# A change to a kernel

A Trainium2 kernel in raw Bass. Each change is traced through the code before it is run; then its result is given, and at the end why.

## The inputs

From the reference program:

~~~python
D_MODEL = 2048
BATCH = 1
SEQ = 256
DEPTH = 1
DEC_BATCH = 8
DEC_SEQ = 8
PAST_LEN = 2048
PAGE_SIZE = 128
HEAD_DIM = 128
H_FOX = 8
DIL_PAIRS = ((128, 1), (512, 4), (2048, 16))
N_GROUPS = 3
H_PER_GROUP = 4
H_DIL = N_GROUPS * H_PER_GROUP
N_BUCKETS = 32
MAX_DISTANCE = 2048
D_FF = -(-(8 * D_MODEL) // (3 * 256)) * 256
D_FOX = H_FOX * HEAD_DIM
D_DIL = H_DIL * HEAD_DIM
D_DIL_OUT = H_PER_GROUP * HEAD_DIM
IN_SPLITS = (D_FOX, 2 * D_FOX, 3 * D_FOX, 3 * D_FOX + H_FOX, 3 * D_FOX + H_FOX + D_DIL, 3 * D_FOX + H_FOX + 2 * D_DIL)
D_IN = 3 * D_FOX + H_FOX + 3 * D_DIL
Q_BLOCK = 128
ATTN_SCALE = HEAD_DIM ** -0.5
RMS_EPS = 1e-6
NEG_INF = -1e30
FORGET_BIAS_INIT = 7.0
kernel_name = 'fox_dilated_hybrid_step'
~~~

The reference program's inputs, by name, type and shape:

~~~text
x_prompt: float32 [1, 256, 2048]
x_sample: float32 [8, 8, 2048]
cache_fox_k: float32 [1, 160, 128, 8, 128]
cache_fox_v: float32 [1, 160, 128, 8, 128]
cache_fox_logf: float32 [1, 160, 128, 8]
page_table: int32 [8, 16]
cache_win1_k: float32 [1, 8, 128, 4, 128]
cache_win1_v: float32 [1, 8, 128, 4, 128]
cache_win2_k: float32 [1, 8, 512, 4, 128]
cache_win2_v: float32 [1, 8, 512, 4, 128]
cache_win3_k: float32 [1, 8, 2048, 4, 128]
cache_win3_v: float32 [1, 8, 2048, 4, 128]
rel_bias_table: float32 [32, 12]
norm_pre_mix: float32 [1, 2048]
norm_post_mix: float32 [1, 2048]
norm_pre_ffn: float32 [1, 2048]
norm_post_ffn: float32 [1, 2048]
w_in: float32 [1, 2048, 7688]
b_forget: float32 [1, 8]
w_gate: float32 [1, 2048, 4096]
b_gate: float32 [1, 4096]
w_o_fox: float32 [1, 1024, 2048]
w_o_dil: float32 [1, 512, 2048]
w_out: float32 [1, 2048, 2048]
w_gate_up: float32 [1, 2048, 11264]
w_down: float32 [1, 5632, 2048]
~~~

## The kernel

This version passes the check below. Parts that the changes do not touch are left out, as marked.

~~~python
from contextlib import ExitStack
import numpy as np
import concourse.bass as bass
from concourse import mybir
F32 = mybir.dt.float32
F32R = mybir.dt.float32r
U32 = mybir.dt.uint32
I32 = mybir.dt.int32
ALU = mybir.AluOpType
ACT = mybir.ActivationFunctionType
AX = mybir.AxisListType.X
P = 128
DM = 2048
KT = DM // P
SEQ, DB, DT = 256, 8, 8
NS = DB * DT
T = SEQ + NS
HD = 128
HF, HG, NG = 8, 4, 3
# ... lines 20 to 25 left out
NPG = PAST // PAGE
DIL = ((128, 1), (512, 4), (2048, 16))
SCALE = HD ** -0.5
# ... lines 29 to 34 left out
U_DQ, U_DK, U_DV = 24, 36, 48
U_GATE = 60
# ... lines 37 to 41 left out
C_ID, C_REV, C_UP, C_LOW, C_CAUSAL, C_UPB, C_TRI, C_SEL, C_HSEL, C_MSK, C_SELX, C_END = 0, 128, 256, 384, 512, 640, 704, 832, 864, 1120, 1128, 1256
# ... lines 43 to 47 left out
def shape_consts():
# ... lines 49 to 60 left out
    head, part, query = np.arange(P) // 32, np.arange(P) % 32 // DT, np.arange(P) % DT
# ... lines 62 to 102 left out
def build(nc, I, O, scratch):
    with ExitStack() as ctx:
# ... lines 105 to 109 left out
        def sb(name, shape, dt, offset):
            size = int(np.prod(shape[1:])) * 4
            assert offset + size <= 229368, name
            at[name] = (offset, offset + size)
            return nc.alloc_sbuf_tensor_at(name, shape, dt, offset=offset)
# ... lines 115 to 121 left out
        ident = sb("ident", [P, P], F32, C0)
        ones = sb("ones", [P, P], F32, C0 + 512)
        cols = sb("cols", [P, 96], F32, C0 + 1024)
        stat = sb("stat", [P, 16], F32, C0 + 1408)
# ... lines 126 to 128 left out
        o32 = sb("o32", [P, HF + HG, T], F32, M0 + 20480)
# ... lines 130 to 134 left out
        Y0 = X0 + 24576 + 12288
# ... lines 136 to 151 left out
        k_stage = sb("k_stage", [P, 2, 3, 256], F32, Y0)
        v_stage = sb("v_stage", [P, 2, T], F32, Y0 + 6144)
        lf = sb("lf", [P, 3, 8], F32, Y0 + 8704)
        lfw = sb("lfw", [P, 8, 24], F32, Y0 + 8800)
        wf = sb("wf", [P, KT, 8], F32, Y0 + 9568)
# ... lines 157 to 164 stand in the diff
        f_pr = sb("f_pr", [P, 384], F32, M0 + 48128)
        f_pt = sb("f_pt", [P, 384], F32, M0 + 49664)
# ... lines 167 to 172 stand in the diff
        kS2 = sb("kS2", [P, 2, 1024], F32, B0 + 57344)
        vnf = sb("vnf", [DT, HF * HD], F32, M0 + 10240)
        kraw = sb("kraw", [P, KRING, 1024], F32, M0 + 35840)
# ... lines 176 to 178 left out
        fe = [sb("fe0", [P, 512 + DT], F32, B0 + 69632), sb("fe1", [P, 512 + DT], F32, Y0 + 12800)]
# ... lines 180 to 182 left out
        dm = sb("dm", [P, 10], F32, M0 + 69440)
# ... lines 184 to 186 left out
        qb = sb("qb", [P, HF, 4, 32], F32, Y0 + 8704)
        tab = sb("tab", [1, P], I32, Y0 + 14880)
        fnb = sb("fnb", [P, 2, NS], F32, Y0 + 15392)
        selx = sb("selx", [P, P], F32, Y0 + 15904)
        sel = sb("sel", [P, 32], F32, Y0 + 16416)
        fm = sb("fm", [P, 2, 26], F32, Y0 + 16544)
        gst = sb("gst", [P, 2, T], F32, Y0 + 6144)
        gl = sb("gl", [P, 4, 2, T], F32, M0 + 35840)
# ... lines 195 to 200 stand in the diff
        od = sb("od", [P, 256], F32, X0 + 35136)
        vnd = sb("vnd", [DT, HDIL * HD], F32, Y0)
        qd = sb("qd", [P, 13 * 32 + 8], F32, Y0 + 8704)
        ds_ = sb("ds_", [P, NG * P + NG * DT], F32, Y0 + 10400)
        pnd = sb("pnd", [DT, 2, 96], F32, Y0 + 12032)
# ... lines 206 to 237 left out
        ps = ctx.enter_context(nc.psum_tensor("ps", [P, 8, 512], F32))
# ... lines 239 to 249 left out
        wf_h, wf_l, f_mm, lf_z, lf_exp, lf_ok, out_lf = [sem(x) for x in (
# ... lines 251 to 260 left out
        pa_s, pa_m, pa_e, pa_p, pa_t, pa_c, pa_o = [sem(f"pa_{x}") for x in "smeptco"]
        pd_c, pd_free = sem("pd_c"), sem("pd_free")
        pd_h = [sem("pd_h0"), sem("pd_h1")]
        pd_s, pd_m, pd_e, pd_p, pd_t, pd_pc, pd_o = [sem(f"pd_{x}") for x in ("s", "m", "e", "p", "t", "pc", "o")]
        tab_ld, lfp_ld, lft_t, lft_ok, tot_ok, suf_mm, fbx_mm, fbx_ok, fb_st = [sem(x) for x in (
# ... lines 266 to 290 left out
        fb1 = nc.dram_tensor("scratch_fb1", (DB, 4, 4, 2, NPG, 32), F32, kind="Internal").ap()
        fbn = nc.dram_tensor("scratch_fbn", (DB, NPG, HF, P), F32, kind="Internal").ap()
        fbd = nc.dram_tensor("scratch_fb", (DB, 16, DT, 1024), F32, kind="Internal").ap()
# ... lines 294 to 369 left out
        def head_piece(g, after):
            e, off = divmod(g - HEAD_AT, 24)
            return e if off == after and 0 <= e < 2 else None
# ... lines 373 to 375 left out
        def wait_pos(eng, s, value):
            if not isinstance(value, int) or value > 0:
                eng.wait_ge(s, value)
# ... lines 379 to 408 left out
        def _(sp):
# ... lines 410 to 435 left out
            for p in range(U_O // 2):
                if p < U_DQ // 2:
                    w, c = w_in, 256 * p
                elif p < U_GATE // 2:
                    hp, kind, g, _ = pair_of(2 * p)
# ... lines 441 to 487 left out
        def _(pool):
            consts = I["shape_consts"]
# ... lines 490 to 511 left out
            pool.dma_start(hsel[:].rearrange("h e n -> h (e n)"), consts[0:HF, C_HSEL:C_HSEL + 2 * P]).then_inc(tab_ld, 16)
            pool.dma_start(msk[:], consts[:, C_MSK:C_MSK + DT]).then_inc(tab_ld, 16)
            pool.dma_start(sel[:], consts[:, C_SEL:C_SEL + 32]).then_inc(tab_ld, 16)
# ... lines 515 to 530 left out
            pool.indirect_dma_start(lfp[:], None, I["cache_fox_logf"][0].rearrange("n t h -> n (t h)"),
                                    bass.IndirectOffsetOnAxis(ap=tcol[:, 0:1], axis=0)).then_inc(lfp_ld, 16)
# ... lines 533 to 542 left out
            pool.dma_start(fbn.rearrange("b g h t -> (b g) (h t)"), fbx[:].rearrange("p h t -> p (h t)")).then_inc(fb_st, 16)
# ... lines 544 to 550 left out
            def store_dil_keys(hp, g):
                s = (4 + NG * hp + g) % 2
                pool.wait_ge(nat_ev, 2 * HF + 12 * hp + 2 * g + 2)
                kd = O[f"win{g + 1}_k_prompt"][0, 0].rearrange("(t p) h d -> p t (h d)", p=P)[:, :, 256 * hp:256 * hp + 256]
                rows = k_stage[:, s, 2 - kd.shape[1]:2, :]
                pool.dma_start(kd, rows).then_inc(k_out[s], 16)
                pool.dma_start(scratch["kd"][:, 512 * g + 256 * hp:512 * g + 256 * hp + 256],
                               k_stage[0:NS, s, 2, :]).then_inc(k_out[s], 16)
            def store_dil_values(hp):
                pool.wait_ge(nat_ev, 2 * HF + 12 * hp + 12)
                for g in range(NG):
                    vd = O[f"win{g + 1}_v_prompt"][0, 0].rearrange("(t p) h d -> p t (h d)", p=P)[:, :, 256 * hp:256 * hp + 256]
                    pool.dma_start(vd, dV[hp][:, 2 - vd.shape[1]:2, 2 * g:2 * g + 2, :].rearrange("p t h d -> p t (h d)")).then_inc(v_out, 16)
            def load_hankel(h):
                pool.dma_start(d_hs[h // 2][:, h % 2], scratch["hankel"][h]).then_inc(pd_h[h % 2], 16)
# ... lines 566 to 585 left out
                pool.dma_start(kraw[:, n % KRING, 0:src.shape[1]], src).then_inc(k_ld[n % KRING], 16)
            pool.wait_ge(fb_st, 16)
            for b in range(DB):
# ... lines 589 to 606 stand in the diff
            pool.wait_ge(pd_free, 2)
            for n in range(KRING):
                load_keys(n)
# ... lines 610 to 618 left out
            def load_bias(b, half):
# ... lines 620 to 624 left out
                rows = fbd[b].rearrange("r i (e n) -> (r i) e n", e=2)[:, :, 256 * half:256 * half + 256]
# ... lines 626 to 631 left out
                wait_pos(pool, nv_d, b)
                pool.dma_start(vnd[:], scratch["vd"][DT * b:DT * b + DT, :]).then_inc(vn_ld, 16)
            def load_head_bias(e, g):
# ... lines 635 to 644 stand in the diff
                pool.wait_ge(v_out, 16 * 9)
                pool.memset(pg[:].rearrange("p e n -> p (e n)"), 0.0)
                pool.memset(drel[:], 0.0).then_inc(drel_z, 1)
# ... lines 648 to 693 left out
            def load_gates(i, k):
                pool.wait_ge(acc_free, i * 4 + (U_O + k - 1))
                pool.dma_start(gl[:, k], halves[bass.ds(i * 4 + k, 1)].rearrange("e p o t -> p (e o) t")).then_inc(g_ld[k], 16)
# ... lines 697 to 704 left out
            for e in range(1, KT - 1):
                pool.wait_ge(sq_done, e + 1)
                wait_pos(pool, sq_added, e - 1)
                pool.tensor_tensor(ssum[:], ssum[:], osq[:, e % 2, :], ALU.add).then_inc(sq_added, 1)
            pool.wait_ge(xT_ld, 16)
            def first_residual(q):
# ... lines 711 to 714 left out
                part = slice(4 * q, 4 * q + 4)
                pool.tensor_tensor(xT[:, part, :], xT[:, part, :], unroot[:].unsqueeze(1).broadcast_to([P, 4, T]), ALU.mult).then_inc(res_p, 1)
                pool.wait_ge(res_p, q + 1)
                pool.dma_start(scratch["x1T"][part].rearrange("k p t -> p k t"), xT[:, part, :]).then_inc(x1_st, 16)
# ... lines 719 to 727 left out
            def copy_windows(b, quarters=0, residuals=0):
                for m, (g, x, n, rows) in enumerate(pieces):
                    unit = m * 18 // len(pieces)
                    if m % 3 == 1 and m // 3 < quarters:
                        part = slice(4 * (m // 3), 4 * (m // 3) + 4)
# ... lines 733 to 754 left out
        def _(pe):
# ... lines 756 to 829 left out
            def decode_setup(u):
# ... lines 831 to 844 left out
                elif u == 3:
# ... lines 846 to 851 left out
                    mm.then_inc(f_mm, 1)
# ... lines 853 to 858 left out
                elif u == 6:
# ... lines 860 to 863 left out
                    pe.matmul(ps[0:8, 6, P:SEQ], lf[:, 1, :], upper[:], start=False, stop=True).then_inc(pa_cum, 1)
# ... lines 865 to 886 left out
            def fox_prompt(t):
                h = fox_head(t, 0)
                if h is not None:
                    pe.wait_ge(acc_free, U_FV + 2)
                    pe.wait_ge(fbx_ok, 1)
# ... lines 892 to 899 stand in the diff
                    for j in range(3):
                        mm = pe.transpose(ps[:, 5, P * j:P * j + P], f_pr[:, P * j:P * j + P], ident[:])
                    mm.then_inc(pa_t, 1)
# ... lines 903 to 909 left out
            def dil_prompt(t):
                h, stage = dil_piece(t)
                if h is None:
# ... lines 913 to 924 stand in the diff
                    for g in range(NG):
                        for j in range(3):
                            mm = pe.transpose(ps[:, 4 + g, P * j:P * j + P], d_prs[hp][:, g, P * j:P * j + P], ident[:])
                    mm.then_inc(pd_t, 1)
                elif stage == 5:
                    pe.wait_ge(pd_pc, h + 1)
                    pe.wait_ge(nat_ev, 2 * HF + 12 * hp + 12)
                    wait_pos(pe, pd_free, h)
# ... lines 933 to 936 left out
                    mm.then_inc(pd_o, 1)
# ... lines 938 to 964 left out
            def transposes(b, s):
                n = N_FOX + wide(b, s)
                pe.wait_ge(k_ld[n % KRING], loads_before(n, KRING))
                if n == N_FOX:
                    pe.wait_ge(pd_free, HG)
# ... lines 970 to 978 left out
            def turn_queries(b):
                if b == 0:
                    pe.wait_ge(pa_free, HF)
                    pe.wait_ge(pd_free, 2)
# ... lines 983 to 1010 left out
            def turn_top(b):
# ... lines 1012 to 1014 left out
                pe.transpose(ps[0:2, 5, 0:P], fm[:, b % 2, 18:20], ident[:]).then_inc(red_tr, 1)
            def spread_top(b):
                pe.wait_ge(red_ok, 5 * b + 2)
# ... lines 1018 to 1024 stand in the diff
                else:
                    pe.wait_ge(pf_ev, 5 * b + r - 1)
                for k in range(4):
                    s = 4 * r + k
                    for e in range(2):
                        c = 64 * k + 32 * e
                        for q in range(4):
                            mm = pe.matmul(ps[32 * q:32 * q + 32, 6 + b % 2 if r % 2 else 5, c:c + 32], fe[e][:, 32 * s:32 * s + 32], selx[:, 32 * q:32 * q + 32],
# ... lines 1033 to 1039 left out
            def turn_sum(b):
                pe.wait_ge(pf_ev, 5 * b + 5)
                pe.transpose(ps[0:2, 5, 0:P], fm[:, b % 2, 22:24], ident[:]).then_inc(red_tr, 1)
# ... lines 1043 to 1135 left out
            def turn_dil_out(b):
# ... lines 1137 to 1140 left out
                for e in range(2):
                    mm = pe.matmul(ps[:, 4, 400 + 16 * e:416 + 16 * e], od[:, P * e:P * e + P], sel[:, 16 * e:16 * e + 16],
                                   start=True, stop=True, **mmx)
# ... lines 1144 to 1149 stand in the diff
                    pe.wait_ge(nat_ev, 2 * NQ)
                elif g == 0:
                    pe.wait_ge(pd_pc, 2 + 3)
                else:
# ... lines 1154 to 1160 stand in the diff
                    pe.wait_ge(pd_pc, 2 + 3 * e + 1)
                for j in range(3):
                    mm = pe.transpose(ps[:, 2 + g % 2, P * j:P * j + P], dp[:, g, P * j:P * j + P], ident[:])
                mm.then_inc(pd_t, 1)
            def head_values(e):
                pe.wait_ge(pd_pc, 2 + 3 * e + 3)
                for g in range(NG):
                    v = dV[1][:, :, 2 * g + e, :]
                    pe.matmul(ps[:, 3, 0:SEQ], v[:, 0, :], dp[:, g, 0:SEQ], start=(g == 0), stop=False, **mmx)
                    mm = pe.matmul(ps[:, 3, P:SEQ], v[:, 1, :], dp[:, g, SEQ:384], start=False, stop=(g == NG - 1), **mmx)
                mm.then_inc(pd_o, 1)
# ... lines 1172 to 1354 left out
        def _(act):
            ahead = [0, 0]
            def split_hi(slot, pslot, landed, kt=KT):
                act.wait_ge(raw_ld[pslot], landed + ahead[pslot])
                act.activation(w_hi[:, slot, 0:kt, :], raw[:, pslot, 0:kt, P * slot:P * slot + P], ACT.Copy).then_inc(hi_done, 1)
# ... lines 1360 to 1372 left out
            for t in range(3):
                rows = P if t < 2 else NS
                act.wait_ge(in_x[t], 16)
                act.activation(junk[t][0:rows, :], x_nat[0:rows, t, :], ACT.Square, accum_out=stat[0:rows, 8 + t:9 + t]).then_inc(x_sq, 1)
                act.wait_ge(x_tr, 4 * t + 2)
                act.activation(xT0[:, 4:8, t * P:t * P + rows], ps[:, 1, 0:4 * rows].rearrange("p (k r) -> p k r", k=4),
                               ACT.Copy).then_inc(x_eva, 1)
            act.wait_ge(rms_d, 1)
            act.activation(stat[:, 8:11], stat[:, 8:11], ACT.Sqrt).then_inc(rms_a, 1)
            def first_high(q):
                act.wait_ge(nrm_ready, q + 1)
                act.activation(act_hi[:, 4 * q:4 * q + 4, :], ntmp[:, q % 2], ACT.Copy).then_inc(nrm_hi, 1)
# ... lines 1385 to 1389 left out
            def nat_rows(u):
# ... lines 1391 to 1394 left out
                else:
                    hp, kind, g, e = pair_of(u)
                    to_k, panel, v_all, h, hs = kind == 1, 4 + NG * hp + g, dV[hp], 2 * g + e, HF + HG * g + 2 * hp + e
                act.wait_ge(nat_t, kvn + 3)
                if to_k:
                    slot = panel % 2
                    if c == 0:
                        wait_pos(act, k_out[slot], 32 * (panel // 2))
                    act.activation(k_stage[:, slot, 0:2, P * c:P * c + P], tiles, ACT.Copy)
                    act.activation(k_stage[0:NS, slot, 2, P * c:P * c + P], ps[0:NS, 2 + c, SEQ:384], ACT.Copy).then_inc(nat_ev, 1)
                else:
                    act.activation(v_all[:, :, h, :], tiles, ACT.Copy)
                    act.activation(sV[:, hs, :], ps[0:NS, 2 + c, SEQ:384], ACT.Copy).then_inc(nat_ev, 1)
            def fox_prompt(t):
# ... lines 1409 to 1416 stand in the diff
                    act.activation(f_pt[:], ps[:, 5, 0:384], ACT.Copy).then_inc(pa_c, 1)
            def dil_prompt(t):
                h, stage = dil_piece(t)
# ... lines 1420 to 1427 stand in the diff
                    act.activation(d_pts[h // 2][:], ps[:, 4:4 + NG, 0:384], ACT.Copy).then_inc(pd_pc, 1)
            act.wait_ge(xT_spill, 16)
            def gate_out(u):
                act.wait_ge(unit_done, (u | 1) + 1 if u < U_O - 2 else u + 1)
                wait_pos(act, g_st[u % 2], 16 * ((u - U_GATE) // 2))
                act.activation(gst[:, u % 2, :], ps[:, u % 2, 0:T], ACT.Sigmoid,
                               bias=cols[:, 64 + u - U_GATE:65 + u - U_GATE]).then_inc(acc_free, 1)
            def gate_split(u, late):
# ... lines 1436 to 1439 left out
                act.activation(w_hi[:, u % 2, ks, :], raw[:, 0, ks, P * (u % 2):P * (u % 2) + P], ACT.Copy).then_inc(hi_done if late else g_half, 1)
            def pair_split(u, late):
# ... lines 1442 to 1445 left out
                act.activation(w_hi[:, :, ks, :].rearrange("p u k c -> p k u c"), raw[:, 0, quarter_at(u // 2, 2 * (u % 2) + late), :].rearrange("p k (u c) -> p k u c", u=2),
                               ACT.Copy).then_inc(hi_done if late else g_half, 1)
# ... lines 1448 to 1459 left out
            for u in range(U_DEC):
# ... lines 1461 to 1466 left out
                if u == 1:
                    act.wait_ge(in_lf, 80)
                    act.activation(wf_hi[:], wf[:], ACT.Copy).then_inc(wf_h, 1)
                if u == 4:
                    act.wait_ge(lf_z, 1)
                    act.activation(lfw[:, 2, :], lfw[:, 1, :], ACT.Exp, scale=-1.0).then_inc(lf_exp, 1)
                fox_prompt(2 * u + 1)
                dil_prompt(2 * u + 1)
            def keys_a(b, s):
# ... lines 1476 to 1482 left out
                act.activation(kT[:, s // 2 % 2, 0:4, P * (s % 2):P * (s % 2) + P], ps[:, 2, :].rearrange("p (h t) -> p h t", h=4),
                               ACT.Copy).then_inc(ke_a, 1)
            def fox_exp(b, part):
# ... lines 1486 to 1489 left out
                act.activation(fe[part][:], fs[:, part, :], ACT.Exp, bias=m[:, 20 + part:21 + part],
                               accum_out=m[:, 22 + part:23 + part]).then_inc(f_exp, 1)
            def fox_probs(b, r):
# ... lines 1493 to 1495 left out
                act.activation(pt[:, 4 * r:4 * r + 4, :].rearrange("p s c -> p (s c)"), ps[:, 6 + b % 2 if r % 2 else 5, 0:256], ACT.Copy).then_inc(pf_ev, 1)
            def fox_new_probs(b):
                act.wait_ge(pf_tr, 5 * b + 5)
                act.activation(pnf[:, b % 2, :], ps[0:DT, 5, 0:64], ACT.Copy).then_inc(pf_ev, 1)
            def dil_exp(b):
                act.wait_ge(d_max, b + 1)
                act.activation(ds_[:], ds_[:], ACT.Exp, bias=dm[:, 0:1], accum_out=dm[:, 1:2]).then_inc(d_exp, 1)
            def dil_probs(b):
# ... lines 1504 to 1509 left out
                act.activation(strided(pg, at_ + 32, [[33, 4], [DT, HG], [4, 2]]), cols_of_g(1).rearrange("p h (r c) -> p c h r", r=2), ACT.Copy)
                act.activation(strided(pg, at_ + 160, [[33, DT], [DT, HG]]), cols_of_g(2).rearrange("p h c -> p c h"), ACT.Copy).then_inc(pd_ev, 1)
            def dil_new_probs(b):
                act.wait_ge(pd_tr, 2 * b + 2)
                new = ps[0:DT, 4, 0:NG * P].rearrange("p (g h c) -> p g h c", g=NG, h=HG)[:, :, :, 0:DT]
                act.activation(pnd[:, b % 2, :].rearrange("p (g h c) -> p g h c", g=NG, h=HG), new, ACT.Copy).then_inc(pd_ev, 1)
            def dil_values_out(b):
                act.wait_ge(nv_d, b + 1)
                if b:
# ... lines 1519 to 1532 stand in the diff
                e = head_piece(g, 15)
                if e is not None:
                    head_probs(e, 0)
                    head_probs(e, 1)
                e = head_piece(g, 16)
                if e is not None:
                    head_probs(e, 2)
            def last_gate():
# ... lines 1541 to 1543 left out
                act.activation(o_hi[:, :, SEQ:T], o32[:, :, SEQ:T], ACT.Copy).then_inc(os_h, 1)
# ... lines 1545 to 1547 left out
            def prompt_hi(c):
                if c == 0:
                    act.wait_ge(sc_done, N_FOX // 2 + N_DIL)
                    act.wait_ge(pd_free, HG)
                act.activation(o_hi[:, 4 * c:4 * c + 4, 0:SEQ], o32[:, 4 * c:4 * c + 4, 0:SEQ], ACT.Copy).then_inc(os_h, 1)
# ... lines 1553 to 1594 left out
            act.activation(rstd[:], ps[:, 7, 0:T], ACT.Sqrt, bias=stat[:, 14:15], scale=1.0 / DM).then_inc(rms_a, 1)
# ... lines 1596 to 1605 left out
            act.activation(xsum[:], ps[:, 6, 0:T], ACT.Copy).then_inc(x1_sum, 1)
# ... lines 1607 to 1669 left out
        def _(dve):
            ch = Tally(vchain)
            def link(ins):
                ch.inc(ins)
                ch.wait(dve)
# ... lines 1675 to 1699 left out
            dve.memset(stat[:, 14:15], EPS).then_inc(cols_ok, 1)
            dve.wait_ge(x_sq, 3)
            dve.tensor_scalar(stat[:, 8:11], stat[:, 8:11], 1.0 / DM, EPS, ALU.mult, ALU.add).then_inc(rms_d, 1)
            dve.wait_ge(rms_a, 1)
            link(dve.reciprocal(stat[:, 11:14], stat[:, 8:11]))
            for t in range(3):
                dve.tensor_scalar(diag[:, t, :], ident[:], stat[:, 11 + t:12 + t], None, ALU.mult).then_inc(x_dg, 1)
# ... lines 1707 to 1734 left out
            def forget_logs():
# ... lines 1736 to 1741 left out
                dve.scalar_tensor_tensor(out=a, in0=z, scalar=-1.0, in1=z, op0=ALU.mult, op1=ALU.max).then_inc(lf_z, 1)
# ... lines 1743 to 1751 left out
                link(dve.tensor_scalar(z, z, 0.0, None, ALU.min))
                dve.scalar_tensor_tensor(out=lf[:].rearrange("p t h -> p (t h)"), in0=p, scalar=-2.0, in1=z,
                                         op0=ALU.mult, op1=ALU.add).then_inc(lf_ok, 1)
            def take_unit(u):
                out = ps[:, u % 2, 0:T]
                if u < U_DQ:
                    kind, h = divmod(u, HF)
                    t_all, slot, hs = foxT, HF * kind + h, h
                else:
# ... lines 1761 to 1770 stand in the diff
                if kind == 1:
                    dve.tensor_copy(t_all[:, slot, :], out[:, 0:SEQ])
                    dve.tensor_copy(sT[:, NQ + hs, :], out[:, SEQ:T])
                dve.tensor_copy(v_stage[:, u % 2, :], out).then_inc(acc_free, 1)
            def decode_setup(u):
# ... lines 1776 to 1787 left out
                elif u == 3:
                    dve.wait_ge(f_mm, 1)
                    dve.tensor_copy(lfT[:], ps[0:8, 6, 0:T]).then_inc(lfT_ok, 1)
                elif u == 4:
                    forget_logs()
                elif u == 6:
                    dve.wait_ge(rvec_st, 16 * NG)
                    dve.wait_ge(sbd_st, 16 * NG)
                    dve.wait_ge(pa_cum, 2)
# ... lines 1797 to 1803 stand in the diff
                                      msk[:].unsqueeze(1).broadcast_to([P, 2 * DB, DT]), ALU.add).then_inc(pre_ok, 1)
                elif u == 10:
                    dve.wait_ge(lfp_ld, 16)
                    dve.tensor_reduce(tot[:, 0, :], lfp[:].rearrange("p (t h) -> p h t", h=HF), AX, ALU.add).then_inc(tot_ok, 1)
# ... lines 1808 to 1810 left out
                elif u == 12:
                    dve.wait_ge(suf_mm, 1)
                    link(dve.tensor_copy(tot[:, 1, :], ps[:, 4, 0:HF]))
                elif u == 14:
                    dve.wait_ge(fbx_mm, 1)
                    for n in range(2):
# ... lines 1817 to 1828 stand in the diff
                    dve.tensor_scalar(x, x, stat[:, 4 + n:5 + n], None, ALU.mult).then_inc(per_key, 1)
            def fox_prompt(t):
# ... lines 1831 to 1840 stand in the diff
                    normalise((f_pr[:, 0:P], f_pr[:, P:384]), pa_p)
                h = fox_head(t, 5)
                if h is not None:
                    dve.wait_ge(pa_o, h + 1)
                    dve.tensor_copy(o32[:, h, 0:SEQ], ps[:, 7, 0:SEQ]).then_inc(pa_free, 1)
            def dil_prompt(t):
# ... lines 1847 to 1864 stand in the diff
                dve.wait_ge(unit_done, u + 1)
                split_lo((u + 2) % 2, raw_slot((u + 2) // 2), u + 2)
                if u == U_DQ:
                    dve.wait_ge(fb_st, 16)
# ... lines 1869 to 1875 left out
            def gate_split(u, late):
                dve.wait_ge(hi_done, u + 1) if late else dve.wait_ge(g_half, u - U_DEC - 1)
                ks = slice(8, KO) if late else slice(0, 8)
                ins = dve.tensor_tensor(w_lo[:, u % 2, ks, :], raw[:, 0, ks, P * (u % 2):P * (u % 2) + P],
# ... lines 1880 to 1882 left out
            def pair_split(u, late):
# ... lines 1884 to 1886 left out
                ins = dve.tensor_tensor(by_unit(w_lo[:, :, ks, :]), raw[:, 0, quarter_at(u // 2, 2 * (u % 2) + late), :].rearrange("p k (u c) -> p k u c", u=2),
# ... lines 1888 to 1922 left out
            def keys_b(b, s):
# ... lines 1924 to 1926 left out
                    dve.wait_ge(pf_tr, 5 * DB)
                if s % 2 == 0 or s == NPG + 1:
# ... lines 1929 to 1934 stand in the diff
                    ins = biased(fs[:, e, 512:], ps[:, 4, DT * e:DT * e + DT], fnb[:, e, DT * b:DT * b + DT], fm[:, b % 2, 9 * e + 8:9 * e + 9])
                ins.then_inc(f_ev, 1)
            def fox_out(b, g):
# ... lines 1938 to 1942 left out
                now = slice(64 * g, 64 * g + 64)
# ... lines 1944 to 1947 left out
                if g == 7:
                    dve.wait_ge(f_ev, 9 * b + 9)
                    dve.tensor_reduce(fm[:, b % 2, 18:20], fm[:, b % 2, 0:18].rearrange("p (e g) -> p e g", e=2), AX, ALU.max).then_inc(red_ok, 1)
            def by_part(x):
                return x.rearrange("r (j q i) -> r j i q", j=4, q=4)
            def fox_top(b):
                dve.wait_ge(red_tr, 4 * b + 1)
                top = row2[:, 0, :].rearrange("r (j i) -> r j i", j=4)
                link(dve.tensor_reduce(top, by_part(ps[0:2, 5, 0:P]), AX, ALU.max, negate=True))
                dve.tensor_copy(by_part(top2[:]), top.unsqueeze(3).broadcast_to([2, 4, DT, 4])).then_inc(red_ok, 1)
# ... lines 1958 to 1960 left out
            def fox_sum(b):
# ... lines 1962 to 1964 left out
                dve.tensor_tensor(sum2[:].rearrange("r (e n) -> r e n", e=2), total.unsqueeze(1).broadcast_to([2, 2, 32]),
                                  ident[0:2, 0:2].unsqueeze(2).broadcast_to([2, 2, 32]), ALU.mult).then_inc(red_ok, 1)
# ... lines 1967 to 1970 left out
            def dil_out(b):
# ... lines 1972 to 1975 left out
                biased(ds_[:], ps[:, 5, 0:NG * P + NG * DT], drel[:], dm[:, 3:4]).then_inc(d_ev, 1)
                dve.wait_ge(d_ev, b + 1)
                dve.tensor_scalar(dm[:, 0:1], dm[:, 3:4], -1.0, None, ALU.mult).then_inc(d_max, 1)
            def dil_normal(b):
                dve.wait_ge(d_exp, b + 1)
                link(dve.reciprocal(dm[:, 2:3], dm[:, 1:2]))
                dve.tensor_scalar(ds_[:], ds_[:], dm[:, 2:3], None, ALU.mult).then_inc(dp_ok, 1)
            def fox_values_out(b):
# ... lines 1984 to 1986 left out
                dve.tensor_scalar(of[:], ps[:, 6 + b % 2, 0:256], fm[:, b % 2, 25:26], None, ALU.mult).then_inc(of_ok, 1)
            def take_fox(b):
                dve.wait_ge(o_tr, b + 1)
                now = slice(b * DT + SEQ, b * DT + SEQ + DT)
                for e in range(2):
                    rows = ps[:, 5 if b < DB - 1 else 4, P * e:P * e + P].rearrange("p (j c) -> p j c", j=4)
                    ins = dve.tensor_copy(o32[:, e:HF:2, now], rows[:, :, DT * e:DT * e + DT])
                ins.then_inc(o_ev, 1)
            def take_dil(b):
                dve.wait_ge(o_tr, DB + b + 1)
                now = slice(b * DT + SEQ, b * DT + SEQ + DT)
# ... lines 1998 to 2011 stand in the diff
                    e = head_piece(g, 6 * m)
                    if e is not None:
                        head_out(e, m)
                e = head_piece(g, 14)
                if e is not None:
                    dve.wait_ge(pd_e, 9 + 5 * e)
                    normalise((dp[:, :, 0:P], dp[:, :, P:384]), pd_p)
# ... lines 2019 to 2025 stand in the diff
                dve.tensor_tensor(o_lo[part], o32[part], o_hi[part].bitcast(F32), ALU.subtract)
            for g in range(STEPS):
# ... lines 2028 to 2032 left out
                elif kn is not None and block_of(kn)[1] > NPG:
# ... lines 2034 to 2071 left out
            dve.tensor_tensor(o_lo[:, :, SEQ:T], o32[:, :, SEQ:T], o_hi[:, :, SEQ:T].bitcast(F32), ALU.subtract).then_inc(o_sp, 1)
# ... lines 2073 to 2095 left out
            for e in range(KT):
# ... lines 2097 to 2101 left out
                dve.tensor_scalar(outT[:, e, :], ps[:, e % 4, 0:T], cols[:, 16 + e:17 + e], None, ALU.mult).then_inc(acc_free, 1)
# ... lines 2103 to 2110 left out
            def low_part(n):
                dve.wait_ge(res_d, n + 1)
                dve.wait_ge(up_hi, n + 1)
                for k in range(2 * n, 2 * n + 2):
                    ins = dve.scalar_tensor_tensor(out=act_lo[:, k, :], in0=xT[:, k, :], scalar=cols[:, 32 + k:33 + k],
# ... lines 2116 to 2227 left out
def kernel(**inputs):
# ... lines 2229 to 2232 left out
    for name in _INS + ['shape_consts', 'bucket_picks']:
# ... lines 2234 to 2236 left out
        ins[name] = nc.dram_tensor(f"in_{name}", a.shape, mybir.dt.from_np(a.dtype), kind="ExternalInput").ap()
# ... lines 2238 to 2244 left out
~~~

## The check

Each version is built for the chip and then run in the instruction-level simulator with its race detector on. The run must end, and the outputs must be finite and agree with the reference within bounds. A version can fail by a data race, a semaphore race, a deadlock, NaN or inf, wrong values, a read of memory that it has not written, or a refusal by the build. The simulator fills memory that was never written with NaN and refuses most reads of bytes that still belong to an earlier tile.

## Change 1, to the kernel above

~~~diff
--- before.py
+++ after.py
@@ -157,8 +157,8 @@
         wf_hi = sb("wf_hi", [P, KT, 8], F32R, Y0 + 10080)
         wf_lo = sb("wf_lo", [P, KT, 8], F32R, Y0 + 10592)
         bfb = sb("bfb", [P, 8], F32, Y0 + 11104)
-        masked = sb("masked", [P, 2 * P], F32, Y0 + 11136)
-        upper, causal = masked[:, 0:P], masked[:, P:2 * P]
+        upper = sb("upper", [P, P], F32, Y0 + 11136)
+        causal = sb("causal", [P, P], F32, Y0 + 11648)
         upb = sb("upb", [NS, NS], F32, Y0 + 12160)
         cTs = sb("cTs", [8, SEQ], F32, Y0 + 10080)
         negsel = sb("negsel", [8, HF, P], F32, M0 + 44032)
@@ -167,6 +167,7 @@
         d_prs = [sb("d_pr0", [P, NG, 384], F32, M0 + 35840)]
         d_pts = [sb("d_pt0", [P, NG, 384], F32, M0 + 40448)]
         d_hs = [sb("d_h0", [P, 2, NG, SEQ], F32, M0 + 45056)]
+        rev = sb("rev", [P, P], F32, Y0 + 12672)
         Z = X0
         KRING, VRING = 3, 4
         vraw = sb("vraw", [P, VRING, 1024], F32, B0 + 53248)
@@ -195,6 +196,7 @@
         gT = sb("gT", [HF, NS], F32, Y0 + 12416)
         dp = sb("dp", [P, NG, 384], F32, Y0)
         dh = sb("dh", [P, SEQ], F32, Y0 + 4608)
+        rev2 = sb("rev2", [P, P], F32, Y0 + 5632)
         kT = sb("kT", [P, 2, HF, 256], F32, M0 + 48128)
         drel = sb("drel", [P, NG * P + NG * DT], F32, X0 + 18432)
         pg = sb("pg", [P, 2, 13 * 32 + 8], F32, X0 + 31744)
@@ -589,18 +591,20 @@
                 for e in range(2):
                     pool.dma_start(fb1[b].rearrange("j q e g t -> e (j q) g t")[e],
                                    fbn[b, :, 4 * e:4 * e + 4].rearrange("g j (q t) -> (j q) g t", q=4)).then_inc(fb_st, 16)
-            for g in range(NG):
-                store_dil_keys(0, g)
-            pool.wait_ge(fb_st, 16 * 2 * DB + 16)
-            pool.dma_start(fbd.rearrange("b r i n -> (b r) i n"),
-                           fb1.rearrange("b j q e g t -> (b j q) (e g t)").unsqueeze(1).broadcast_to([DB * 16, DT, 1024])).then_inc(fb_st, 16)
-            pool.wait_ge(f_mm, 1)
-            pool.dma_start(selx[:], consts[:, C_SELX:C_SELX + P]).then_inc(pd_c, 16)
+            store_dil_keys(0, 0)
+            store_dil_keys(0, 1)
             pool.wait_ge(hank_st, 64)
             pool.wait_ge(v_out, 32)
             pool.wait_ge(pa_free, HF)
             load_hankel(0)
             load_hankel(1)
+            store_dil_keys(0, 2)
+            pool.wait_ge(fb_st, 16 * 2 * DB + 16)
+            pool.dma_start(fbd.rearrange("b r i n -> (b r) i n"),
+                           fb1.rearrange("b j q e g t -> (b j q) (e g t)").unsqueeze(1).broadcast_to([DB * 16, DT, 1024])).then_inc(fb_st, 16)
+            pool.wait_ge(f_mm, 1)
+            pool.dma_start(rev[:], consts[:, C_REV:C_REV + P]).then_inc(pd_c, 16)
+            pool.dma_start(selx[:], consts[:, C_SELX:C_SELX + P]).then_inc(pd_c, 16)
             store_dil_values(0)
             pool.wait_ge(v_out, 32 + 16 * NG)
             pool.wait_ge(fb_st, 16 * 2 * DB + 32)
@@ -635,10 +639,9 @@
                 if e == 0 and g == 0:
                     pool.wait_ge(k_out[0], 160)
                     pool.wait_ge(k_out[1], 160)
-                elif g:
-                    pool.wait_ge(pd_e, 4 + 5 * e + g)
+                    pool.dma_start(rev2[:], consts[:, C_REV:C_REV + P]).then_inc(pd_h[0], 16)
                 else:
-                    pool.wait_ge(pd_e, 7)
+                    pool.wait_ge(pd_s, 2 + 3 * e + g)
                 pool.dma_start(dh[:], scratch["hankel"][2 + e, :, g, :]).then_inc(pd_h[0], 16)
             def window_setup():
                 pool.wait_ge(pd_free, HG)
@@ -892,8 +895,10 @@
                     queries, keys = foxT[:, h, :], foxT[:, HF + h, :]
                     pe.matmul(ps[:, 4, 0:P], queries[:, 0:P], keys[:, 0:P], start=True, stop=False, **mmx)
                     pe.matmul(ps[:, 4, 0:P], negsel[:, h, :], cTs[:, 0:P], start=False, stop=False, **mmx)
+                    pe.matmul(ps[:, 4, 0:P], ident[:], causal[:], start=False, stop=False, **mmx)
                     pe.matmul(ps[:, 4, P:384], queries[:, P:SEQ], keys, start=False, stop=False, **mmx)
-                    pe.matmul(ps[:, 4, P:384], negsel[:, h, :], cTs[:], start=False, stop=True, **mmx).then_inc(pa_s, 1)
+                    pe.matmul(ps[:, 4, P:384], negsel[:, h, :], cTs[:], start=False, stop=False, **mmx)
+                    pe.matmul(ps[:, 4, SEQ:384], ident[:], causal[:], start=False, stop=True, **mmx).then_inc(pa_s, 1)
                 h = fox_head(t, 3)
                 if h is not None:
                     pe.wait_ge(pa_p, h * 2 + 2)
@@ -913,12 +918,16 @@
                     return
                 hp, e = divmod(h, 2)
                 if stage == 0:
+                    pe.wait_ge(pd_c, 16)
+                    pe.wait_ge(pd_h[h % 2], 16 * (h // 2) + 16)
                     wait_pos(pe, pd_pc, h)
                     pe.wait_ge(acc_free, U_DQ + 18 * hp + 12 + 2)
                     for g in range(NG):
                         queries, keys = dT[hp][:, 2 * g + e, :], dT[hp][:, 6 + 2 * g + e, :]
                         pe.matmul(ps[:, 4 + g, 0:P], queries[:, 0:P], keys[:, 0:P], start=True, stop=False, **mmx)
-                        mm = pe.matmul(ps[:, 4 + g, P:384], queries[:, P:SEQ], keys, start=False, stop=True, **mmx)
+                        pe.matmul(ps[:, 4 + g, 0:P], rev[:], d_hs[hp][:, e, g, P:SEQ], start=False, stop=False, **mmx)
+                        pe.matmul(ps[:, 4 + g, P:384], queries[:, P:SEQ], keys, start=False, stop=False, **mmx)
+                        mm = pe.matmul(ps[:, 4 + g, P:384], rev[:], d_hs[hp][:, e, g, :], start=False, stop=True, **mmx)
                     mm.then_inc(pd_s, 1)
                 elif stage == 3:
                     pe.wait_ge(pd_p, h * 2 + 2)
@@ -1018,7 +1027,7 @@
                 pe.transpose(ps[:, 5, P:P + 2], top2[:], ident[0:2, 0:2]).then_inc(red_tr, 1)
             def turn_fox(b, r):
                 if r == 0:
-                    pe.wait_ge(pd_c, 16)
+                    pe.wait_ge(pd_c, 32)
                     pe.wait_ge(f_exp, 2 * b + 2)
                 elif r == 1:
                     wait_pos(pe, of_ok, b - 1)
@@ -1144,6 +1153,7 @@
                 mm.then_inc(o_tr, 1)
             def head_scores(e, g):
                 pe.wait_ge(acc_free, U_DQ + 32)
+                pe.wait_ge(pd_h[0], 16 * (3 * e + g + 3))
                 if g == 2:
                     pe.wait_ge(pd_e, 4 + 5 * e + 1)
                 elif e == 0:
@@ -1154,7 +1164,9 @@
                     pe.wait_ge(pd_free, 3)
                 queries, keys = dT[1][:, 2 * g + e, :], dT[1][:, 6 + 2 * g + e, :]
                 pe.matmul(ps[:, 2 + g % 2, 0:P], queries[:, 0:P], keys[:, 0:P], start=True, stop=False, **mmx)
-                pe.matmul(ps[:, 2 + g % 2, P:384], queries[:, P:SEQ], keys, start=False, stop=True, **mmx).then_inc(pd_s, 1)
+                pe.matmul(ps[:, 2 + g % 2, 0:P], rev2[:], dh[:, P:SEQ], start=False, stop=False, **mmx)
+                pe.matmul(ps[:, 2 + g % 2, P:384], queries[:, P:SEQ], keys, start=False, stop=False, **mmx)
+                pe.matmul(ps[:, 2 + g % 2, P:384], rev2[:], dh[:], start=False, stop=True, **mmx).then_inc(pd_s, 1)
             def head_turn(e, g):
                 pe.wait_ge(pd_p, 6 + 2 * e)
                 if g == 2:
@@ -1409,8 +1421,8 @@
                 h = fox_head(t, 0)
                 if h is not None:
                     act.wait_ge(pa_m, h * 2 + 2)
-                    act.activation(f_pr[:, 0:P], f_pr[:, 0:P], ACT.Exp, bias=stat[:, 0:1], accum_out=stat[:, 2:3]).then_inc(pa_e, 1)
-                    act.activation(f_pr[:, P:384], f_pr[:, P:384], ACT.Exp, bias=stat[:, 1:2], accum_out=stat[:, 3:4]).then_inc(pa_e, 1)
+                    act.activation(f_pr[:, 0:P], ps[:, 4, 0:P], ACT.Exp, bias=stat[:, 0:1], accum_out=stat[:, 2:3]).then_inc(pa_e, 1)
+                    act.activation(f_pr[:, P:384], ps[:, 4, P:384], ACT.Exp, bias=stat[:, 1:2], accum_out=stat[:, 3:4]).then_inc(pa_e, 1)
                 h = fox_head(t, 3)
                 if h is not None:
                     act.wait_ge(pa_t, h + 1)
@@ -1420,8 +1432,8 @@
                 if stage == 0:
                     act.wait_ge(pd_m, h * 2 + 2)
                     d_pr = d_prs[h // 2]
-                    act.activation(d_pr[:, :, 0:P], d_pr[:, :, 0:P], ACT.Exp, bias=stat[:, 0:1], accum_out=stat[:, 2:3]).then_inc(pd_e, 1)
-                    act.activation(d_pr[:, :, P:384], d_pr[:, :, P:384], ACT.Exp, bias=stat[:, 1:2], accum_out=stat[:, 3:4]).then_inc(pd_e, 1)
+                    act.activation(d_pr[:, :, 0:P], ps[:, 4:4 + NG, 0:P], ACT.Exp, bias=stat[:, 0:1], accum_out=stat[:, 2:3]).then_inc(pd_e, 1)
+                    act.activation(d_pr[:, :, P:384], ps[:, 4:4 + NG, P:384], ACT.Exp, bias=stat[:, 1:2], accum_out=stat[:, 3:4]).then_inc(pd_e, 1)
                 elif stage == 3:
                     act.wait_ge(pd_t, h + 1)
                     wait_pos(act, pd_o, h)
@@ -1519,14 +1531,23 @@
                     act.wait_ge(o_tr, DB + b)
                 act.activation(od[:], ps[:, 6 + b % 2, 0:256], ACT.Copy).then_inc(od_ok, 1)
             def head_exp(e):
-                act.wait_ge(pd_m, 5 + e)
+                act.wait_ge(pd_m, 8 + 4 * e)
                 act.wait_ge(pd_e, 4 + 5 * e + 3)
                 act.activation(dp[:, :, 0:P], dp[:, :, 0:P], ACT.Exp, bias=stat[:, 0:1], accum_out=stat[:, 2:3]).then_inc(pd_e, 1)
                 act.activation(dp[:, :, P:384], dp[:, :, P:384], ACT.Exp, bias=stat[:, 1:2], accum_out=stat[:, 3:4]).then_inc(pd_e, 1)
+            def head_copy(e, g):
+                act.wait_ge(pd_s, 2 + 3 * e + g + 1)
+                if e and g == 0:
+                    act.wait_ge(pd_o, 3)
+                act.activation(dp[:, g, :], ps[:, 2 + g % 2, 0:384], ACT.Copy).then_inc(pd_e, 1)
             def head_probs(e, g):
                 act.wait_ge(pd_t, 2 + 3 * e + g + 1)
                 act.activation(dp[:, g, :], ps[:, 2 + g % 2, 0:384], ACT.Copy).then_inc(pd_pc, 1)
             def heads(g):
+                for m in range(NG):
+                    e = head_piece(g, 6 * m)
+                    if e is not None:
+                        head_copy(e, m)
                 e = head_piece(g, 13)
                 if e is not None:
                     head_exp(e)
@@ -1761,10 +1782,7 @@
                     hp, kind, g, e = pair_of(u)
                     t_all, slot, hs = dT[hp], 6 * kind + 2 * g + e, HF + HG * g + 2 * hp + e
                 if kind == 0:
-                    if u < U_DQ:
-                        dve.tensor_scalar(t_all[:, slot, :], out[:, 0:SEQ], SCALE, None, ALU.mult)
-                    else:
-                        dve.tensor_scalar(backwards(t_all[:, slot, :]), by_block(out[:, 0:SEQ]), SCALE, None, ALU.mult)
+                    dve.tensor_scalar(t_all[:, slot, :], out[:, 0:SEQ], SCALE, None, ALU.mult)
                     dve.tensor_scalar(sT[:, hs, :], out[:, SEQ:T], SCALE, None, ALU.mult).then_inc(acc_free, 1)
                     return
                 dve.wait_ge(nat_t, kv_of(u) + 1)
@@ -1797,7 +1815,6 @@
                     dve.tensor_copy(gT[:], ps[0:HF, 7, 0:NS])
                     dve.tensor_scalar(negsel[:], ident[0:8, 0:8].unsqueeze(2).broadcast_to([8, HF, P]), -1.0, None, ALU.mult)
                     dve.tensor_copy(cTs[:], ps[0:8, 6, 0:SEQ]).then_inc(pa_pre, 1)
-                    dve.memset(masked[:, 0:P], 0.0)
                 elif u == 8:
                     dve.wait_ge(rel_mm, 1)
                     dve.tensor_tensor(fnb[:].rearrange("p e (b t) -> p (e b) t", t=DT), ps[:, 5, 0:2 * NS].rearrange("p (b t) -> p b t", t=DT),
@@ -1817,12 +1834,6 @@
                         ins = dve.tensor_tensor(fbx[:, 4 * n:4 * n + 4, :], ps[:, 6 + n, :].rearrange("p (h t) -> p h t", h=4),
                                                 tot[:, 1, 4 * n:4 * n + 4].unsqueeze(2).broadcast_to([P, 4, P]), ALU.add)
                     ins.then_inc(fbx_ok, 1)
-            def biased(out, scores, bias, top):
-                return dve.tensor_tensor_reduce(out=out, in0=scores, in1=bias, scale=1.0, scalar=-3e38, op0=ALU.add, op1=ALU.max, accum_out=top)
-            def backwards(x):
-                return bass.AP(x.tensor, x.offset + P - 1, [list(x.ap[0]), [P, 2], [-1, P]])
-            def by_block(x):
-                return x.rearrange("p (t c) -> p t c", t=2)
             def normalise(parts, per_key):
                 link(dve.reciprocal(stat[:, 4:6], stat[:, 2:4]))
                 for n, x in enumerate(parts):
@@ -1831,10 +1842,8 @@
                 h = fox_head(t, 0)
                 if h is not None:
                     dve.wait_ge(pa_s, h + 1)
-                    wait_pos(dve, pa_t, h)
-                    biased(f_pr[:, 0:P], ps[:, 4, 0:P], causal[:], stat[:, 8:9])
-                    link(biased(f_pr[:, P:384], ps[:, 4, P:384], masked[:], stat[:, 9:10]))
-                    dve.tensor_scalar(stat[:, 0:2], stat[:, 8:10], -1.0, None, ALU.mult).then_inc(pa_m, 2)
+                    dve.tensor_reduce(stat[:, 0:1], ps[:, 4, 0:P], AX, ALU.max, negate=True).then_inc(pa_m, 1)
+                    dve.tensor_reduce(stat[:, 1:2], ps[:, 4, P:384], AX, ALU.max, negate=True).then_inc(pa_m, 1)
                 h = fox_head(t, 1)
                 if h is not None:
                     dve.wait_ge(pa_e, h * 2 + 2)
@@ -1847,18 +1856,14 @@
                 h, stage = dil_piece(t)
                 if stage == 0:
                     dve.wait_ge(pd_s, h + 1)
-                    dve.wait_ge(pd_h[h], 16)
-                    wait_pos(dve, pd_t, h)
-                    bias = d_hs[0][:, h]
-                    biased(d_prs[0][:, :, 0:P], ps[:, 4:4 + NG, 0:P], bias[:, :, P:SEQ], stat[:, 8:9])
-                    link(biased(d_prs[0][:, :, P:384], ps[:, 4:4 + NG, P:384], bias, stat[:, 9:10]))
-                    dve.tensor_scalar(stat[:, 0:2], stat[:, 8:10], -1.0, None, ALU.mult).then_inc(pd_m, 2)
+                    for n, part in enumerate((slice(0, P), slice(P, 384))):
+                        dve.tensor_reduce(stat[:, n:n + 1], ps[:, 4:4 + NG, part], mybir.AxisListType.XY, ALU.max, negate=True).then_inc(pd_m, 1)
                 elif stage == 1:
                     dve.wait_ge(pd_e, h * 2 + 2)
                     normalise((d_prs[h // 2][:, :, 0:P], d_prs[h // 2][:, :, P:384]), pd_p)
                 elif stage == 5:
                     dve.wait_ge(pd_o, h + 1)
-                    dve.tensor_copy(backwards(o32[:, HF + h, 0:SEQ]), by_block(ps[:, 7, 0:SEQ])).then_inc(pd_free, 1)
+                    dve.tensor_copy(o32[:, HF + h, 0:SEQ], ps[:, 7, 0:SEQ]).then_inc(pd_free, 1)
             for u in range(U_DEC):
                 fox_prompt(2 * u)
                 dil_prompt(2 * u)
@@ -1929,6 +1934,8 @@
                     wait_pos(dve, sc_done, pair_scored(b, s))
                 dve.tensor_copy(kT[:, s // 2 % 2, 4:8, P * (s % 2):P * (s % 2) + P],
                                 ps[:, 3, :].rearrange("p (h t) -> p h t", h=4)).then_inc(ke_b, 1)
+            def biased(out, scores, bias, top):
+                return dve.tensor_tensor_reduce(out=out, in0=scores, in1=bias, scale=1.0, scalar=-3e38, op0=ALU.add, op1=ALU.max, accum_out=top)
             def fox_new_out(b):
                 dve.wait_ge(fq_mm, 2 * b + 2)
                 for e in range(2):
@@ -1998,14 +2005,11 @@
                 dve.tensor_copy(o32[:, HF:, now].rearrange("p (w e) q -> p e w q", e=2),
                                 ps[:, 4, 400:432].rearrange("p (e w q) -> p e w q", e=2, w=2)).then_inc(o_ev, 1)
             def head_out(e, g):
-                dve.wait_ge(pd_s, 2 + 3 * e + g + 1)
-                dve.wait_ge(pd_h[0], 16 * (3 * e + g + 2))
-                if e and g == 0:
-                    dve.wait_ge(pd_o, 3)
-                biased(dp[:, g, 0:P], ps[:, 2 + g % 2, 0:P], dh[:, P:SEQ], dm[:, 4 + g:5 + g])
-                biased(dp[:, g, P:384], ps[:, 2 + g % 2, P:384], dh[:], dm[:, 7 + g:8 + g]).then_inc(pd_e, 1)
+                dve.wait_ge(pd_e, 4 + 5 * e + g + 1)
+                dve.tensor_reduce(dm[:, 4 + g:5 + g], dp[:, g, 0:P], AX, ALU.max)
+                dve.tensor_reduce(dm[:, 7 + g:8 + g], dp[:, g, P:384], AX, ALU.max).then_inc(pd_m, 1)
                 if g == 2:
-                    dve.wait_ge(pd_e, 4 + 5 * e + 3)
+                    dve.wait_ge(pd_m, 7 + 4 * e)
                     dve.tensor_reduce(stat[:, 0:2], dm[:, 4:10].rearrange("p (t g) -> p t g", t=2), AX, ALU.max, negate=True).then_inc(pd_m, 1)
             def heads(g):
                 for m in range(NG):
@@ -2019,7 +2023,7 @@
                 e = head_piece(g, 19)
                 if e is not None:
                     dve.wait_ge(pd_o, 3 + e)
-                    dve.tensor_copy(backwards(o32[:, HF + 2 + e, 0:SEQ]), by_block(ps[:, 3, 0:SEQ])).then_inc(pd_free, 1)
+                    dve.tensor_copy(o32[:, HF + 2 + e, 0:SEQ], ps[:, 3, 0:SEQ]).then_inc(pd_free, 1)
             def prompt_lo(c):
                 dve.wait_ge(os_h, c + 1)
                 part = (slice(None), slice(4 * c, 4 * c + 4), slice(0, SEQ))
~~~

### Trace

Step 1. Hunks in order.
- `masked` splits into `upper` (Y0+11136) and `causal` (Y0+11648), on the same bytes.
- New `rev` at Y0+12672, 512 bytes; new `rev2` at Y0+5632, 512 bytes.
- Pool: hankel loads move ahead of `store_dil_keys(0, 2)`; `rev` and `selx` loads both add 16 to `pd_c`.
- `load_head_bias`: loads `rev2` on `pd_h[0]`; later loads wait on `pd_s`.
- PE fox: two `ident` x `causal` matmuls in bank 4.
- PE dilated: waits on `pd_c` and `pd_h`, `rev` matmuls in banks 4 to 6.
- `turn_fox` waits `pd_c` 32.
- `head_scores`: `pd_h[0]` wait, `rev2` matmuls in banks 2 and 3.
- ACT: Exp reads PSUM; new `head_copy`; `head_exp` waits `pd_m` 8+4e.
- DVE: queries and outputs no longer reversed, maxima by `tensor_reduce`, the zeroing of `masked` removed, `biased` moved, `head_out` reads `dp`.

Step 2. Is the arithmetic equivalent? Formerly query rows were reversed per 128-block and hankel row i was added to row i. Now row m is query m, and `rev[:]` as stationary operand picks hankel row 127-m. The output copy drops the matching reversal. For fox, columns 0:128 get `causal`. In 128:384, keys 0..127 are unmasked and keys 128..255 sit at 256:384, where `causal` is added. The old `[0, causal]` mask gave the same, so the removed memset is not needed. The values agree.

Step 3. Do the PSUM flags hold? The first matmul has `start=True` over 0:P and clears the bank's bits. The next ones on 0:P accumulate. The first on P:384 finds clear bits and overwrites, and the later ones add, as the Trainium skill's PSUM page describes. Outputs stay within 384 fp32 columns of one bank.

Step 4. Fox ordering. ACT now writes `f_pr` and reads bank 4. For head h, ACT has already run `act.wait_ge(pa_t, h + 1)` for the previous head, so PE's reads of `f_pr` are finished. PE reaches head h+1 only after its `pa_p` wait for head h, and `pa_p` follows `pa_e`. The bank 4 read is therefore finished too. `pa_m` grows by 1+1 and ACT waits for 2h+2, so both statistics have landed.

Step 5. Dilated heads 0 and 1. PE waits `pd_h[h % 2]` at 16, and each of the two semaphores has one hankel load at this point. ACT writes `d_pr` for h=1 after its own earlier `pd_t` wait of 1. Banks 4..6 are overwritten by transposes only after `pd_p`, hence after `pd_e`. `pd_m` ends at 4.

Step 6. Later heads. `pd_h[0]` goes 16 (hankel), 32 (`rev2`), 48 (`dh` for 0,0). PE waits 48 for (0,0), which needs every increment issued. `dh` for g=1 is issued after `pd_s` 3, and PE waits 64. For e=1, g=0 the load waits `pd_s` 5 and PE waits 96. These are complete sums, so `rev2` and `dh` have landed.
`pd_e` for e=0: copies take it to 5, 6, 7 and exps to 9; e=1 starts from 9. The bank 2 reuse at g=2 waits for 5. `pd_m`: 5, 6, 7, then 8; `head_exp` waits 8, and for e=1 the values are 11 and 12. `dp` is rewritten for e=1 after `pd_o` 3.

Step 7. SBUF tenants. `rev` spans Y0+12672..13184. It overlaps `qb` (ends 12800), `pnd` (ends 12800) and `fe1` (from 12800). `fe1` is written after scores, which follow `turn_queries` with `pe.wait_ge(pd_free, 2)`, hence after the last `rev` matmul. The writer of `qb` is left out. `gT` ends exactly at 12672. `rev2` spans 5632..6144, touching `k_stage` (both `k_out` at 160 are waited for) and `vnd`, which comes after the heads.

Step 8. Pool order. Could waiting `pa_free` HF before `store_dil_keys(0, 2)` form a cycle? Panel 6 is first required by panel 8 on slot 0, at `k_out[0]` 128, around units 50 and 51. Panel 7 needs only panel 5, stored earlier. The fox schedule function is left out, but dilated head 0 starts after `acc_free` 38, and its hankel shares bytes with `f_pr`, so fox finishes about there. No cycle shows.

Step 9. Who guarantees `rev` before its first read? Pool issues, with nothing between:
`pool.dma_start(rev[:], ...).then_inc(pd_c, 16)` and `pool.dma_start(selx[:], ...).then_inc(pd_c, 16)`.
PE's first dilated piece does `pe.wait_ge(pd_c, 16)`. Both transfers are in flight on one semaphore, which ends at 32. Each of 16 engines posts +1 for its own share, and the Trainium skill's page "DMA: Bandwidth & Descriptors" states that two DMAs sharing a semaphore can fill the count before the first has fully landed. For instance, 10 increments from `rev` and 6 from `selx` give 16 while six shares of `rev` are missing.

Step 10. Does another wait on PE close it? Stage 0 also waits `pd_h` (hankel, issued earlier), `acc_free` 38 and `pd_pc`. None follows `rev` landing. Issue order on the Pool queue does not help, since that page says completion is not ordered between DMAs. `turn_fox` waits 32, a full sum, but that comes after both `rev` uses. Elsewhere separate semaphores are used for loads that overlap: `in_x[t]`, `pd_h[0]`/`pd_h[1]`, `k_ld` per slot. Here the wait at 16 can be met by increments of either load.

Step 11. Weighing. Arithmetic, banks, counts and reuse of `dp`, `f_pr` and `d_pr` hold. The one fault found is the wait of 16 on `pd_c` with 32 outstanding, whose consequence would be an unordered read of `rev`. It is met as an ambiguous semaphore wait at the first dilated head. The doubt is whether the detector treats two transfers of one queue as ordered. The forecast is a semaphore race.

Verdict before the run: it fails with a semaphore race (chance of passing: 35 in 100).

### Result

The version failed with a semaphore race.

~~~text
SemaphoreRace: PE (I-8080) waits for semaphore $161 pd_c >= 16, which can be met by Pool (I-861) (incremented it to 16) and also by Pool (I-862) (incremented it to 32): on hardware the wait may pass after either.
~~~

## Trying a fix

Step 9 found it. Pool I-861 (`rev`, to 16) and I-862 (`selx`, to 32) are in flight together on `pd_c`, so PE I-8080, the stage 0 wait for 16, can pass on mixed increments. PE must wait for the full 32; the other printed wait, in `turn_fox`, already does.

~~~diff
--- before.py
+++ after.py
@@ -919,5 +919,5 @@
                 hp, e = divmod(h, 2)
                 if stage == 0:
-                    pe.wait_ge(pd_c, 16)
+                    pe.wait_ge(pd_c, 32)
                     pe.wait_ge(pd_h[h % 2], 16 * (h // 2) + 16)
                     wait_pos(pe, pd_pc, h)
~~~

A count of 32 needs every increment of both loads, so `rev` has landed before its first matmul and no uncounted increment remains. Pool issues `selx` directly after `rev`, with no wait between them, so the higher count adds no dependency that could close a cycle. The patch changes no space. The main doubt is a hidden second fault, such as the left-out writer of `qb`, whose last bytes overlap `rev`. Chance of passing: 77 in 100.

The patched version passed the check.

The run confirms that the full count of 32 closes the race and that no second fault shows under this check; the patched version was not run on a chip. The patch cures the fault. It gives up one overlap: the first dilated head now also waits for `selx`, which it does not read. A Pool wait for 16 between the two loads would be another place to mend. The concern about `qb` rested on left-out lines.

## Why change 1 failed

The deciding rule is in the DMA page of the Trainium skill: a Pool DMA posts +1 from each of 16 engines, and two DMAs in flight on one semaphore can fill a count before the first has landed.

Before the change only the `selx` load is printed as raising `pd_c`, so a wait for 16 was a full sum.

By the same page a chip could be harmed too: PE could multiply by a partly stale `rev`, giving wrong values (not run).

The trace in hindsight. The forecast was right. Step 9 decided it, by setting the wait of 16 against a final count of 32, and step 10 found no other wait that covers `rev`. One remark in step 10 is false: "Elsewhere separate semaphores are used for loads that overlap". The `hsel`, `msk` and `sel` loads follow one another on `tab_ld`, and `rev2` and the first `dh` share `pd_h[0]`, guarded by the full sum 48.

Step 8 rested on left-out schedule lines, and step 7 left the writer of `qb` and the timing of `vnd` to unseen code. The result settles the doubt in step 11: the detector does not treat the two Pool transfers as ordered. The patched version, which differs only in the wait, also settles under this check the doubts of steps 7 and 8.

To carry over. When a change adds a second DMA on a semaphore that already serves another load, compare each wait with the sum of the increments that have already landed and all those that may be in flight at that point. While both loads can be in flight, a wait for the first load's share alone does not prove that the first load landed.
